# A change to a kernel

A Trainium2 kernel in Tile for eight cores. Each change is traced through the code before it is run; then its result is given, and at the end why.

## The inputs

From the reference program:

~~~python
D_MODEL = 2048
BATCH = 1
SEQ = 256
DEPTH = 1
D_MIX = D_MODEL
A_HEADS = 4
A_HEAD_DIM = 128
A_VDIM = 2 * A_HEAD_DIM
A_WIDTH = A_HEADS * A_VDIM
Q_BLOCK = 128
M_HEADS = 4
M_QK_DIM = 128
M_VDIM = 256
M_WIDTH = M_HEADS * M_VDIM
M_CHUNK = 128
CONV_K = 4
GATE_CAP = 15.0
D_FF = 256 * ((8 * D_MODEL // 3 + 255) // 256)
EPS = 1e-6
SPLIT_SIZES = [
    A_HEADS * 2 * A_HEAD_DIM,
    A_HEADS * 2 * A_HEAD_DIM,
    A_WIDTH,
    M_HEADS * M_QK_DIM,
    M_HEADS * M_QK_DIM,
    M_WIDTH,
    M_WIDTH,
    M_HEADS,
    M_HEADS,
]
N_IN = sum(SPLIT_SIZES)
kernel_name = 'hymba_style_diffattn_mlstm_macaron'
_drawn_inputs = setup_float32
def setup_float32(seed: int = 0) -> dict:
    key = jax.random.key(0)
    ks = jax.random.split(key, 24)
    f32 = jnp.float32
    def nrm(k, shape, scale):
        return jax.random.normal(k, shape, f32) * scale
    def gain(k, shape):
        return 1.0 + 0.02 * jax.random.normal(k, shape, f32)
    f_bias = jnp.linspace(3.0, 6.0, M_HEADS, dtype=f32)[None, :] + nrm(ks[13], (DEPTH, M_HEADS), 0.1)
    return {
        'x': nrm(ks[0], (BATCH, SEQ, D_MODEL), 1.0),
        'ffn1_norm': gain(ks[1], (DEPTH, D_MODEL)),
        'ffn1_w_gate': nrm(ks[2], (DEPTH, D_MODEL, D_FF), D_MODEL ** -0.5),
        'ffn1_w_up': nrm(ks[3], (DEPTH, D_MODEL, D_FF), D_MODEL ** -0.5),
        'ffn1_w_down': nrm(ks[4], (DEPTH, D_FF, D_MODEL), D_FF ** -0.5),
        'mix_norm': gain(ks[5], (DEPTH, D_MODEL)),
        'w_in': nrm(ks[6], (DEPTH, D_MODEL, N_IN), D_MODEL ** -0.5),
        'lam_q1': nrm(ks[7], (DEPTH, A_HEAD_DIM), 0.1),
        'lam_k1': nrm(ks[8], (DEPTH, A_HEAD_DIM), 0.1),
        'lam_q2': nrm(ks[9], (DEPTH, A_HEAD_DIM), 0.1),
        'lam_k2': nrm(ks[10], (DEPTH, A_HEAD_DIM), 0.1),
        'attn_head_norm': gain(ks[11], (DEPTH, A_HEADS, A_VDIM)),
        'conv_w': nrm(ks[12], (DEPTH, CONV_K, 1, 2 * M_HEADS * M_QK_DIM), CONV_K ** -0.5),
        'conv_b': nrm(ks[14], (DEPTH, 2 * M_HEADS * M_QK_DIM), 0.01),
        'b_igate': nrm(ks[15], (DEPTH, M_HEADS), 0.1),
        'b_fgate': f_bias,
        'mlstm_head_norm': gain(ks[16], (DEPTH, M_HEADS, M_VDIM)),
        'w_out': nrm(ks[17], (DEPTH, D_MIX, D_MODEL), D_MIX ** -0.5),
        'ffn2_norm': gain(ks[18], (DEPTH, D_MODEL)),
        'ffn2_w_gate': nrm(ks[19], (DEPTH, D_MODEL, D_FF), D_MODEL ** -0.5),
        'ffn2_w_up': nrm(ks[20], (DEPTH, D_MODEL, D_FF), D_MODEL ** -0.5),
        'ffn2_w_down': nrm(ks[21], (DEPTH, D_FF, D_MODEL), D_FF ** -0.5),
        'final_norm': gain(ks[22], (D_MODEL,)),
    }
def setup_float32(seed=0):
    import zlib
    import numpy as np
    out = dict(_drawn_inputs(seed))
    spreads = {}
    factors = {'ffn1_norm': 5.133,
     'mix_norm': 2.869,
     'lam_k1': 3.802,
     'lam_q2': 3.709,
     'attn_head_norm': 142.518,
     'conv_b': 64.0,
     'b_igate': 200.0,
     'mlstm_head_norm': 188.994,
     'ffn2_norm': 28.343,
     'final_norm': 22.564}
    for name, (base, spread) in spreads.items():
        noise = np.random.default_rng([zlib.crc32(name.encode()), seed]).standard_normal(out[name].shape)
        drawn = base * np.exp(spread * noise) if base else spread * noise
        out[name] = __import__('jax').numpy.asarray(drawn.astype(out[name].dtype))
    for name, factor in factors.items():
        out[name] = (out[name] * factor).astype(out[name].dtype)
    return out
def setup_inputs():
    return {k: jnp.asarray(v).astype(jnp.bfloat16) for k, v in setup_float32(0).items()}
~~~

## The kernel

This version passes the check below. Parts that the changes do not touch are left out, as marked.

~~~python
import numpy as np
import concourse.bass as bass
from concourse import mybir
BF = mybir.dt.bfloat16
F32 = mybir.dt.float32
F16 = mybir.dt.float16
AF = mybir.ActivationFunctionType
OP = mybir.AluOpType
AX = mybir.AxisListType
ALL8 = ("core_a", "core_b", "hbm")
HEAD = ("core_b", "hbm")
def input_shard_spec():
# ... lines 13 to 26 left out
def kernel(tc, ins, outs):
    nc = tc.nc
    PE, V, S, P = nc.tensor, nc.vector, nc.scalar, nc.gpsimd
    out = outs[0]
    EPS = 1e-6
    D = 2048
    NEG = -1.0e30
    SC = 128.0 ** -0.5
    LAM_INIT = 0.2
    HSC = 1.0 / 16
    XSC = 1.0 / 16
    SYNC_DEP = mybir.DependencyInfo(mybir.DependencyClass.Sync, mybir.DependencyReason.DATA)
    table = np.zeros((8, 128, 12), np.float32)
# ... lines 40 to 45 left out
    with (
        tc.sbuf_pool(name="one", bufs=1) as one,
        tc.sbuf_pool(name="wrk", bufs=2) as wrk,
        tc.psum_pool(name="acc", bufs=4) as accp,
        tc.psum_pool(name="mx", bufs=4) as mxp,
    ):
        def acc(shape, dt=F32):
# ... lines 53 to 58 stand in the diff
            if len(stream) >= depth:
# ... lines 60 to 79 stand in the diff
            for a in range(2):
                nc.sync.dma_start(
                    out=xin[a][:, cq * 1024:(cq + 1) * 1024],
                    in_=xsrc[:, a, cq * 1024:(cq + 1) * 1024])
        xload(0)
# ... lines 85 to 99 left out
        WA1, WB1 = gu_tiles()
# ... lines 101 to 110 left out
        flags = one.tile([128, 12], F32, name="flags")
# ... lines 112 to 117 left out
        wload(wd1[0:64, 5, :], wd1s[640:704, :])
        wi = ins["w_in"][0].rearrange("(k p) c -> p k c", p=128)
        WT = one.tile([128, 16, 512], BF, name="WT")
        WV = one.tile([128, 16, 264], BF, name="WV")
        off0 = nc.s_assert_within(hh * 128 * (2 - tt) + tt * 3072, 0, 3456)
# ... lines 123 to 135 stand in the diff
        maskT = one.tile([128, 128], F32, name="maskT")
        maskN = one.tile([128, 128], BF, name="maskN")
        def sel(t, init, op, fill, cm, st):
            P.memset(t[:], init)
# ... lines 140 to 146 left out
        onesf = one.tile([128, 128], F32, name="onesf")
# ... lines 148 to 150 left out
        negbig = one.tile([128, 128], F32, name="negbig")
        V.memset(negbig[:], NEG)
        epst = one.tile([128, 1], F32, name="epst")
        V.memset(epst[:], EPS)
        epsx = one.tile([128, 1], F32, name="epsx")
# ... lines 156 to 175 left out
        RB = [one.tile([128, 8, 256], F16, name="RB%d" % a) for a in range(2)]
        XS = [[one.tile([128, 256], BF if s else F16, name="XS%d%d" % (s, a)) for a in range(2)] for s in range(2)]
        XG0 = [one.tile([128, 8, 256], F16, name="XG0%d" % a) for a in range(2)]
        XF = [one.tile([128, 8, 258], BF, name="XF%d" % a) for a in range(2)]
        XG = [[t[:] for t in XG0], [t[:, :, 0:256] for t in XF]]
        SS = [[one.tile([1, 128], F32, name="SS%d%d" % (s, a)) for a in range(2)] for s in range(2)]
        SG = [[one.tile([8, 128], F32, name="SG%d%d" % (s, a)) for a in range(2)] for s in range(2)]
        YS = [one.tile([128, 256], BF, name="YS%d" % a) for a in range(2)]
        YG = [t[:].bitcast(BF) for t in RB]
        HS = [[one.tile([128, 256], BF, name="HS%d%d" % (a, g)) for g in range(2)]
# ... lines 186 to 191 left out
        shared = [t[:] for t in (*RB, *XG0, *XF, *SG[0], *SG[1])] + [HG[a][g] for a in range(2) for g in (2, 3)]
        with tc.collective(replica_groups=[list(range(8))], shared_outs=shared, sems=24) as cc:
            sem_iter = iter(cc.sems)
            def gather(dst, src, pat="R p f -> S p R f", whole=None, kind="repeat"):
# ... lines 196 to 205 stand in the diff
            V.tensor_copy(g1[:], pA[:])
            xT = one.tile([128, 16, 256], F16, name="xT", tag="xT")
            def transposes(kg):
                pt = mx([128, 2, 256], BF)
                for kk in range(2):
                    for a in range(2):
                        k = kg * 2 + kk
                        PE.transpose(pt[:, kk, a * 128:(a + 1) * 128], xin[a][:, k * 128:(k + 1) * 128], identb[:])
# ... lines 214 to 237 stand in the diff
                    PE.matmul(pr[:], lhsT=onesf[:], rhs=dg[:], start=True, stop=True)
                    V.tensor_copy(Rb1[:, a * 128:(a + 1) * 128], pr[:])
            def silu_mul(hdst, pg, pu, R, shape, tagx, sc=1.0):
# ... lines 241 to 251 stand in the diff
                for i in range(2):
# ... lines 253 to 259 stand in the diff
                    for j in range(2):
# ... lines 261 to 301 stand in the diff
                for j in range(5):
                    yield wload(wd2[:, j * 8:(j + 1) * 8, :], wd2s[j * 128:(j + 1) * 128, :, :])
                wd2h = wd2s[640:704].rearrange("q (i b) c -> q b i c", b=2)
                yield wload(wd2[0:64, 40:44, :], wd2h[:, 0])
                yield wload(wd2[64:128, 40:44, :], wd2h[:, 1])
            loads2 = load_2()
            def release(n, inst):
                for i in range(n):
                    d = next(loads2, None)
                    if d is not None and i == 0:
                        tc.add_manual_dep(d.ins, inst.ins.name, SYNC_DEP, reason="after exchange")
# ... lines 313 to 334 left out
            nlam = one.tile([128, 1], F32, name="nlam")
# ... lines 336 to 343 left out
            yA = one.tile([128, 2], F32, name="yA")
            V.tensor_scalar(out=yA[:], in0=pb[:, 4:6], scalar1=flags[:, 0:1], scalar2=1.0 - LAM_INIT, op0=OP.mult, op1=OP.mult)
            yB = one.tile([128, 2], F32, name="yB")
# ... lines 347 to 351 left out
            def down1(a, q0):
                ta = slice(a * 128, (a + 1) * 128)
# ... lines 354 to 371 left out
            def send_x(s, a, psrc, scale, gcol):
                ta = slice(a * 128, (a + 1) * 128)
                V.scalar_tensor_tensor(out=XR[:, :, ta], in0=psrc, scalar=scale, in1=XR[:, :, ta], op0=OP.mult, op1=OP.add)
                V.tensor_tensor(out=XS[s][a][:].rearrange("p (i t) -> p i t", i=2), in0=XR[:, :, ta],
                                in1=pb[:, gcol:gcol + 2].unsqueeze(2).to_broadcast([128, 2, 128]), op=OP.mult)
# ... lines 377 to 388 stand in the diff
                if nat:
                    PE.matmul(pr[:, 128:129], lhsT=SG[s][a][:], rhs=onesf[0:8, 0:1], start=True, stop=True)
# ... lines 391 to 420 stand in the diff
            for a in range(2):
                V.memset(Vt[a][:, 256:257], 1.0)
            CN = one.tile([128, 257], BF, name="CN")
# ... lines 424 to 467 stand in the diff
                V.tensor_scalar(out=th[:], in0=e2[:], scalar1=-30.0, scalar2=15.0, op0=OP.mult, op1=OP.add)
# ... lines 469 to 479 stand in the diff
                cm = sc1(a, "cm", 2)
                V.tensor_copy(cm[:], pcm[:])
                u = sc1(a, "u")
# ... lines 483 to 489 stand in the diff
                        PE.matmul(pc[:, c, :], lhsT=dgw[:, c * 4 + j, :], rhs=T4[:, c, a * 128 + j:a * 128 + j + 128], start=(j == 0), stop=(j == 3))
# ... lines 491 to 497 stand in the diff
                        diag = kb == a
                        o = pS[:, c, kb * 128:(kb + 1) * 128]
# ... lines 500 to 664 stand in the diff
                    pt = acc([128, 2, 2, 128])
                    for j in range(2):
                        for i in range(2):
                            for k in range(16):
                                PE.matmul(pt[:, i, j, :], lhsT=W[:, k, i, j * 128:(j + 1) * 128], rhs=xk(k), start=(k == 0), stop=(k == 15))
                    silu_mul(HS[a][g][:].rearrange("p (j t) -> p j t", j=2), pt[:, 0], pt[:, 1], R2, [128, 2, 128], "")
                    gather(HG[a][g], HS[a][g][:])
                pt = acc([128, 2, 128])
# ... lines 673 to 681 stand in the diff
                    PE.transpose(pxn[:, i, :], XR[:, i, a * 128:(a + 1) * 128], identf[:])
                xn = one.tile([128, 256], F32, name="xn%d" % a)
                S.copy(xn[:], pxn[:].rearrange("p i t -> p (i t)"))
                pd = acc([128, 256])
# ... lines 686 to 698 left out
                S.activation(jf[:], x3[:], AF.Square, accum_out=sq3[:])
                V.tensor_copy(FS[a][:, 256:257], sq3[:])
                V.tensor_tensor(out=FS[a][:, 257:258], in0=sq3[:], in1=FS[a][:, 256:257], op=OP.subtract)
                gather(FG[a][:], FS[a][:])
# ... lines 703 to 718 stand in the diff
~~~

## The check

Each version is built for the chip and then run in the instruction-level simulator with its race detector on. The run must end, and the outputs must be finite and agree with the reference within bounds. A version can fail by a data race, a semaphore race, a deadlock, NaN or inf, wrong values, a read of memory that it has not written, or a refusal by the build. The simulator fills memory that was never written with NaN and refuses most reads of bytes that still belong to an earlier tile. Tile gives a tile its slot at its first write; tiles of one tag take their slots in the order in which the code first writes them, while other ready work may be reordered; a deadlock over slots is found when the kernel is built.

## Change 1, to the kernel above

~~~diff
--- before.py
+++ after.py
@@ -53,6 +53,9 @@
             return accp.tile(shape, dt, name="acc", tag="acc")
         def mx(shape, dt=F32):
             return mxp.tile(shape, dt, name="mx", tag="mx")
+        ET = mybir.EngineType
+        region = tc.manual_schedule(engines={ET.PE, ET.DVE, ET.Activation, ET.SP, ET.Pool})
+        region.__enter__()
         stream = []
         def wload(dst, src, depth=3):
             d = nc.sync.dma_start(out=dst, in_=src)
@@ -60,20 +63,12 @@
                 tc.add_manual_dep(d.ins, stream[-depth].ins.name, SYNC_DEP, reason="pace")
             stream.append(d)
             return d
-        ORDER = mybir.DependencyInfo(mybir.DependencyClass.NoSync, mybir.DependencyReason.DATA)
-        def table(n, after=None):
-            t = S.add_instruction(mybir.InstLoadActFuncSet(name=nc.get_next_instruction_name(), act_func_set_id=n, ins=[], outs=[]))
-            t = getattr(t, "ins", t)
-            if after is not None:
-                tc.add_manual_dep(t, after.ins.name, ORDER, reason="table")
-            return t
-        def behind(i, t):
-            tc.add_manual_dep(i.ins, t.name, ORDER, reason="table")
-            return i
+        def table(n):
+            S.add_instruction(mybir.InstLoadActFuncSet(name=nc.get_next_instruction_name(), act_func_set_id=n, ins=[], outs=[]))
         LNEXP, SILU = 6, 18
         stgA = one.tile([16, 128], BF, name="stgA")
         nc.scalar.dma_start(out=stgA[:], in_=ins["ffn1_norm"][0].rearrange("(k i) -> k i", i=128))
-        t0 = table(LNEXP)
+        table(LNEXP)
         xin = [one.tile([128, D], BF, name="xin%d" % a, tag="xa%d" % a) for a in range(2)]
         xsrc = ins["x"][0].rearrange("(a p) c -> p a c", p=128)
         def xload(cq):
@@ -123,13 +118,14 @@
         off1 = nc.s_assert_within(hh * 128 * (2 - tt) + tt * 3456 + 128, 0, 3968)
         off2 = hh * 256 + tt * 4096 + 1024
         off4 = hh * 256 + tt * 2048 + 2048
-        wload(WT[:, :, 0:128], wi[:, :, bass.ds(off0, 128)])
-        wload(WT[:, :, 128:256], wi[:, :, bass.ds(off1, 128)])
-        for k in range(0, 16, 8):
-            wload(WT[:, k:k + 8, 256:512], wi[:, k:k + 8, bass.ds(off2, 256)])
         for k in range(0, 16, 8):
             wload(WV[:, k:k + 8, 0:256], wi[:, k:k + 8, bass.ds(off4, 256)])
         wload(WV[:, :, 256:264], wi[:, :, 6144:6152])
+        for k in range(0, 16, 8):
+            wload(WT[:, k:k + 8, 0:128], wi[:, k:k + 8, bass.ds(off0, 128)])
+            wload(WT[:, k:k + 8, 128:256], wi[:, k:k + 8, bass.ds(off1, 128)])
+        for k in range(0, 16, 8):
+            wload(WT[:, k:k + 8, 256:512], wi[:, k:k + 8, bass.ds(off2, 256)])
         identb = one.tile([128, 128], BF, name="identb")
         identf = one.tile([128, 128], F32, name="identf")
         tri = one.tile([128, 128], F32, name="tri")
@@ -196,10 +192,12 @@
                 s = next(sem_iter)
                 n = cc.remote_dma_broadcast_einops(dst, src, remote_sem=s, **{kind: pat})
                 cc.wait_inc(s, n, acquire=[whole if whole is not None else dst])
-            MS = tc.manual_schedule
-            ET = mybir.EngineType
-            start_region = MS(engines={ET.PE, ET.DVE, ET.Activation})
-            start_region.__enter__()
+            def warm(n, w=256, rhs=None):
+                for _ in range(n):
+                    pw = mx([128, w])
+                    PE.matmul(pw[:], lhsT=identb[:], rhs=rhs if rhs is not None else WV[:, 0, 0:256],
+                              start=True, stop=True)
+            warm(16, 128, identb[:])
             pA = mx([128, 16], BF)
             PE.transpose(pA[:, :], stgA[:], identb[0:16, 0:16])
             g1 = one.tile([128, 16], F32, name="g1")
@@ -214,24 +212,24 @@
                 V.tensor_tensor(out=xT[:, kg * 2, :], in0=pt[:, 0, :], in1=g1[:, kg * 2:kg * 2 + 1].to_broadcast([128, 256]), op=OP.mult)
                 S.activation(xT[:, kg * 2 + 1, :], pt[:, 1, :], AF.Identity, scale=g1[:, kg * 2 + 1:kg * 2 + 2])
             Rb1 = one.tile([128, 256], F32, name="Rb1")
+            ss4 = one.tile([128, 2, 2], F32, name="ss4")
+            def square(q, a):
+                junk = wrk.tile([128, 1024], BF, name="junk", tag="E1", bufs=1)
+                S.activation(junk[:], xin[a][:, q * 1024:(q + 1) * 1024], AF.Square, accum_out=ss4[:, a, q:q + 1])
             def x_stats():
-                ss4 = one.tile([128, 2, 2], F32, name="ss4")
-                for q in range(2):
-                    for a in range(2):
-                        junk = wrk.tile([128, 1024], BF, name="junk", tag="E1", bufs=1)
-                        S.activation(junk[:], xin[a][:, q * 1024:(q + 1) * 1024], AF.Square, accum_out=ss4[:, a, q:q + 1])
                 ssx = one.tile([128, 2], F32, name="ssx")
                 V.tensor_tensor(out=ssx[:], in0=ss4[:, :, 0], in1=ss4[:, :, 1], op=OP.add)
                 lnx = one.tile([128, 2], F32, name="lnx")
-                behind(S.activation(lnx[:], ssx[:], AF.Ln, scale=1.0 / D, bias=epst[:]), t0)
+                S.activation(lnx[:], ssx[:], AF.Ln, scale=1.0 / D, bias=epst[:])
                 rx = one.tile([128, 2], F32, name="rx")
-                rxi = S.activation(rx[:], lnx[:], AF.Exp, scale=-0.5)
+                S.activation(rx[:], lnx[:], AF.Exp, scale=-0.5)
+                table(SILU)
                 dgs = []
                 for a in range(2):
                     dg = wrk.tile([128, 128], F32, name="dg", tag="dg")
                     V.tensor_scalar(out=dg[:], in0=identf[:], scalar1=rx[:, a:a + 1], scalar2=None, op0=OP.mult)
                     dgs.append(dg)
-                return table(SILU, rxi), dgs
+                return dgs
             def x_rows(dgs):
                 for a, dg in enumerate(dgs):
                     pr = mx([128, 128])
@@ -241,11 +239,10 @@
                 gp = wrk.tile(shape, F32, name="gp", tag="gp" + tagx)
                 V.tensor_tensor(out=gp[:], in0=pg, in1=R, op=OP.mult)
                 e = wrk.tile(shape, F32, name="e", tag="e" + tagx)
-                act = S.activation(e[:], gp[:], AF.Silu)
+                S.activation(e[:], gp[:], AF.Silu)
                 gu = wrk.tile(shape, F32, name="gu", tag="gp" + tagx)
                 V.scalar_tensor_tensor(out=gu[:], in0=pu, scalar=sc, in1=R, op0=OP.mult, op1=OP.mult)
                 V.tensor_tensor(out=hdst, in0=gu[:], in1=e[:], op=OP.mult)
-                return act
             hT = one.tile([128, 6, 256], F16, name="hT")
             V.memset(hT[64:128, 5, :], 0.0)
             def gu_mm(pt, W, c0, k, xk, f0=0, n=256):
@@ -253,7 +250,7 @@
                     PE.matmul(pt[:, i, f0:f0 + n], lhsT=W[:, k, i, c0:c0 + 128], rhs=xk,
                               start=(k == 0 and i == 0), stop=(k == 15), skip_group_check=True)
             def ffn1_evac(j, pt):
-                return silu_mul(hT[:, j, :], pt[:, 0, :], pt[:, 1, :], Rb1[:], [128, 256], "", HSC)
+                silu_mul(hT[:, j, :], pt[:, 0, :], pt[:, 1, :], Rb1[:], [128, 256], "", HSC)
             pts = [acc([128, 2, 256]) for _ in range(2)]
             def first_tiles(k0, k1):
                 for k in range(k0, k1):
@@ -261,41 +258,53 @@
                         gu_mm(pts[j], WA1, j * 128, k, xT[:, k, :])
             for kg in range(4):
                 transposes(kg)
+            square(0, 0)
             first_tiles(0, 4)
+            square(0, 1)
             for kg in range(4, 8):
                 transposes(kg)
                 first_tiles(2 * kg - 4, 2 * kg - 2)
-            t1, dgs = x_stats()
+            square(1, 0)
+            square(1, 1)
+            dgs = x_stats()
             first_tiles(12, 16)
+            p5 = acc([128, 256])
+            p2 = acc([128, 2, 256])
+            def half_tile(k0, k1):
+                for k in range(k0, k1):
+                    for i in range(2):
+                        PE.matmul(p5[i * 64:(i + 1) * 64, :], lhsT=WB1[:, k, i, 384:448], rhs=xT[:, k, :],
+                                  start=(k == 0), stop=(k == 15), skip_group_check=True)
+            def tile_b(j, pt, k0, k1):
+                for k in range(k0, k1):
+                    gu_mm(pt, WB1, (j - 2) * 128, k, xT[:, k, :])
+            half_tile(0, 4)
+            tile_b(2, p2, 0, 4)
             x_rows(dgs)
-            start_region.__exit__(None, None, None)
-            pe_region = MS(engines={ET.PE})
-            pe_region.__enter__()
-            behind(ffn1_evac(0, pts[0]), t1)
+            ffn1_evac(0, pts[0])
             ffn1_evac(1, pts[1])
-            p5 = acc([128, 256])
-            for k in range(16):
-                for i in range(2):
-                    PE.matmul(p5[i * 64:(i + 1) * 64, :], lhsT=WB1[:, k, i, 384:448], rhs=xT[:, k, :],
-                              start=(k == 0), stop=(k == 15), skip_group_check=True)
+            half_tile(4, 8)
+            tile_b(2, p2, 4, 8)
+            p3 = acc([128, 2, 256])
+            tile_b(3, p3, 0, 8)
+            p4 = acc([128, 2, 256])
+            tile_b(4, p4, 0, 8)
+            half_tile(8, 12)
+            for j, pt in ((2, p2), (3, p3), (4, p4)):
+                tile_b(j, pt, 8, 12)
+            half_tile(12, 16)
             silu_mul(hT[0:64, 5, :], p5[0:64, :], p5[64:128, :], Rb1[0:64, :], [64, 256], "h", HSC)
-            p2 = acc([128, 2, 256])
-            for k in range(16):
-                gu_mm(p2, WB1, 0, k, xT[:, k, :])
-            ffn1_evac(2, p2)
-            for j in (3, 4):
-                p34 = acc([128, 2, 256])
-                for k in range(16):
-                    gu_mm(p34, WB1, (j - 2) * 128, k, xT[:, k, :])
-                last = ffn1_evac(j, p34)
-            t2 = table(LNEXP, last)
+            for j, pt in ((2, p2), (3, p3), (4, p4)):
+                tile_b(j, pt, 12, 16)
+                ffn1_evac(j, pt)
+            table(LNEXP)
             wo = one.tile([128, 16, 256], BF, name="wo", tag="xT")
             wos = ins["w_out"][0].rearrange("(k p) c -> p k c", p=128)
-            for k in range(0, 16, 8):
-                wload(wo[:, k:k + 8, :], wos[:, k:k + 8, :])
             WA2, WB2 = gu_tiles()
             wd2 = one.tile([128, 44, 256], BF, name="wd2", tag="wd")
             def load_2():
+                for k in range(0, 16, 8):
+                    yield wload(wo[:, k:k + 8, :], wos[:, k:k + 8, :])
                 yield from load_a(WA2, gate2, up2, 0, 16, 8)
                 yield from load_b(WB2, gate2, up2)
                 wd2s = ins["ffn2_w_down"][0].rearrange("(r q) c -> q r c", r=8)
@@ -377,12 +386,14 @@
                 gather(XG[s][a], XS[s][a][:])
                 sq = wrk.tile([128, 2, 128], BF, name="sq", tag="sq")
                 S.activation(sq[:], XR[:, :, ta], AF.Square)
+                return sq
+            def send_stats(s, a, sq):
                 ps = mx([1, 128])
                 for i in range(2):
                     PE.matmul(ps[:], lhsT=onesb[:], rhs=sq[:, i, :], start=(i == 0), stop=(i == 1))
                 S.copy(SS[s][a][:], ps[:])
                 gather(SG[s][a][:], SS[s][a][:], "R o t -> S (R o) t")
-            def recv_stats(s, a, nat, first=None):
+            def recv_stats(s, a, nat):
                 pr = mx([128, 129])
                 PE.matmul(pr[:, 0:128], lhsT=onesf[0:8, :], rhs=SG[s][a][:], start=True, stop=True)
                 n = 128
@@ -391,30 +402,26 @@
                     n = 129
                 ln = wrk.tile([128, 129], F32, name="lnr", tag="lnr")
                 q = XSC * XSC if s == 0 else 1.0
-                li = S.activation(ln[:, 0:n], pr[:, 0:n], AF.Ln, scale=q / D, bias=epsx[:] if s == 0 else epst[:])
-                if first is not None:
-                    behind(li, first)
+                S.activation(ln[:, 0:n], pr[:, 0:n], AF.Ln, scale=q / D, bias=epsx[:] if s == 0 else epst[:])
                 Rb = one.tile([128, 129], F32, name="Rb%d%d" % (s, a))
-                return Rb, S.activation(Rb[:, 0:n], ln[:, 0:n], AF.Exp, scale=-0.5)
-            def warm(n):
-                for _ in range(n):
-                    pw = mx([128, 512])
-                    PE.matmul(pw[:], lhsT=identb[:], rhs=wo[:, 0:2, :].rearrange("p k c -> p (k c)"), start=True, stop=True)
+                S.activation(Rb[:, 0:n], ln[:, 0:n], AF.Exp, scale=-0.5)
+                return Rb
             def sum1(a):
                 pS = acc([128, 2, 128])
                 for r in range(8):
                     PE.matmul(pS[:].rearrange("p i t -> p (i t)"), lhsT=identb[:], rhs=RB[a][:, r, :], start=(r == 0), stop=(r == 7))
-                send_x(0, a, pS[:], 0.5 / HSC, 0)
+                return send_x(0, a, pS[:], 0.5 / HSC, 0)
             for a, q0 in ((0, 0), (0, 2), (1, 0)):
                 for _ in down1(a, q0):
                     pass
             dn = down1(1, 2)
             next(dn)
             next(dn)
-            sum1(0)
+            sq0 = sum1(0)
             for _ in dn:
                 pass
-            warm(10)
+            send_stats(0, 0, sq0)
+            warm(12)
             T4 = one.tile([128, 4, 259], F16, name="T4")
             V.memset(T4[:, :, 0:3], 0.0)
             Vt = [one.tile([128, 257], F16, name="Vt%d" % a) for a in range(2)]
@@ -424,44 +431,28 @@
             m1 = one.tile([128, 1], F32, name="m1")
             Yg = [None, None]
             gates = [None, None]
-            def w_in(a):
-                xg = XG[0][a]
-                def xk(k):
-                    return xg[:, k // 2, (k % 2) * 128:(k % 2 + 1) * 128]
-                pV = acc([128, 264])
+            def sc1(a, nm, w=1):
+                return one.tile([128, w], F32, name="%s_%d" % (nm, a))
+            G = [{}, {}]
+            def xk(a, k):
+                return XG[0][a][:, k // 2, (k % 2) * 128:(k % 2 + 1) * 128]
+            def pv(a):
+                G[a]["pV"] = pV = acc([128, 264])
                 for k in range(16):
-                    mm = PE.matmul(pV[:], lhsT=xk(k), rhs=WV[:, k, :], start=(k == 0), stop=(k == 15))
+                    mm = PE.matmul(pV[:], lhsT=xk(a, k), rhs=WV[:, k, :], start=(k == 0), stop=(k == 15))
                     if k == 0:
-                        release(4 if a == 0 else 99, mm)
-                    if k % 8 == 7:
-                        yield
-                Rb, _ = recv_stats(0, a, True, t2 if a == 0 else None)
+                        release(6 if a == 0 else 99, mm)
+            def gate(a):
+                Rb = recv_stats(0, a, True)
+                pV = G[a]["pV"]
                 g8 = wrk.tile([128, 8], F32, name="g8", tag="g8")
                 V.scalar_tensor_tensor(out=g8[:], in0=pV[:, 256:264], scalar=Rb[:, 128:129], in1=bc[:, 2:10], op0=OP.mult, op1=OP.add)
                 V.tensor_tensor(out=g8[:], in0=g8[:], in1=flags[:, 4:12], op=OP.mult)
-                g2 = one.tile([128, 2], F32, name="g2_%d" % a)
-                V.reduce_sum(g2[:], g8[:].rearrange("p (i h) -> p i h", i=2), axis=AX.X)
-                gates[a] = g2
-                gate_chain(a)
+                e2 = sc1(a, "e2", 2)
+                V.reduce_sum(e2[:], g8[:].rearrange("p (i h) -> p i h", i=2), axis=AX.X)
+                V.tensor_scalar(out=e2[:], in0=e2[:], scalar1=600.0, scalar2=-600.0, op0=OP.min, op1=OP.max)
+                S.activation(e2[:], e2[:], AF.Exp, scale=2.0 / 15.0)
                 S.activation(Vt[a][:, 0:256], pV[:, 0:256], AF.Identity, scale=Rb[:, 128:129])
-                yield
-                for h in range(2):
-                    pT = acc([128, 2, 128])
-                    for g in range(2):
-                        for k in range(16):
-                            PE.matmul(pT[:, g, :], lhsT=WT[:, k, (2 * h + g) * 128:(2 * h + g + 1) * 128], rhs=xk(k), start=(k == 0), stop=(k == 15))
-                            if k % 8 == 7:
-                                yield
-                    V.tensor_tensor(out=T4[:, 2 * h:2 * h + 2, 3 + a * 128:3 + (a + 1) * 128], in0=pT[:],
-                                    in1=Rb[:, 0:128].unsqueeze(1).to_broadcast([128, 2, 128]), op=OP.mult)
-                    yield
-            def sc1(a, nm, w=1):
-                return one.tile([128, w], F32, name="%s_%d" % (nm, a))
-            GS = [{}, {}]
-            def gate_chain(a):
-                e2 = sc1(a, "e2", 2)
-                V.tensor_scalar(out=e2[:], in0=gates[a][:], scalar1=600.0, scalar2=-600.0, op0=OP.min, op1=OP.max)
-                S.activation(e2[:], e2[:], AF.Exp, scale=2.0 / 15.0)
                 V.tensor_scalar(out=e2[:], in0=e2[:], scalar1=1.0, scalar2=None, op0=OP.add)
                 V.reciprocal(e2[:], e2[:])
                 th = sc1(a, "th", 2)
@@ -469,11 +460,17 @@
                 lnv = sc1(a, "lnv")
                 S.activation(lnv[:], th[:, 1:2], AF.Exp, scale=-1.0)
                 S.activation(lnv[:], lnv[:], AF.Ln, bias=1.0)
-                GS[a]["th"], GS[a]["lnv"] = th, lnv
-            def mixer(a):
-                ta = slice(3 + a * 128, 3 + (a + 1) * 128)
-                K = 128 * (a + 1)
-                th, lnv = GS[a]["th"], GS[a]["lnv"]
+                G[a].update(Rb=Rb, th=th, lnv=lnv)
+            def tproj(a, g, k0=0, k1=16):
+                if g % 2 == 0 and k0 == 0:
+                    G[a]["pT"] = acc([128, 2, 128])
+                for k in range(k0, k1):
+                    PE.matmul(G[a]["pT"][:, g % 2, :], lhsT=WT[:, k, g * 128:(g + 1) * 128], rhs=xk(a, k), start=(k == 0), stop=(k == 15))
+            def tevac(a, h):
+                V.tensor_tensor(out=T4[:, 2 * h:2 * h + 2, 3 + a * 128:3 + (a + 1) * 128], in0=G[a]["pT"][:],
+                                in1=G[a]["Rb"][:, 0:128].unsqueeze(1).to_broadcast([128, 2, 128]), op=OP.mult)
+            def cum(a):
+                th, lnv = G[a]["th"], G[a]["lnv"]
                 pcm = mx([128, 2])
                 PE.matmul(pcm[:, 0:1], lhsT=tri[:], rhs=lnv[:], start=True, stop=True)
                 PE.matmul(pcm[:, 1:2], lhsT=onesf[:], rhs=lnv[:], start=True, stop=True)
@@ -483,7 +480,33 @@
                 V.tensor_tensor(out=u[:], in0=th[:, 0:1], in1=cm[:, 0:1], op=OP.add)
                 du = wrk.tile([128, 128], F32, name="du", tag="du", bufs=1)
                 V.tensor_scalar(out=du[:], in0=identf[:], scalar1=u[:], scalar2=None, op0=OP.mult)
-                yield
+                G[a].update(cm=cm, u=u, du=du)
+            def decay(a):
+                cm, u = G[a]["cm"], G[a]["u"]
+                pU = mx([128, 128])
+                PE.matmul(pU[:], lhsT=onesf[:], rhs=G[a]["du"][:], start=True, stop=True)
+                Mb = one.tile([128, 128], F32, name="Mb%d" % a)
+                V.tensor_tensor_scan(out=Mb[:], data0=pU[:], data1=negbig[:], initial=(0.0 if a == 0 else m1[:]), op0=OP.max, op1=OP.max)
+                ar = wrk.tile([128, 128], F32, name="ar", tag="ar", bufs=1)
+                V.tensor_tensor(out=ar[:], in0=maskT[:], in1=Mb[:], op=OP.subtract)
+                Dm = wrk.tile([128, 128], F32, name="Dm", tag="Dm", bufs=1)
+                S.activation(Dm[:], ar[:], AF.Exp, bias=u[:])
+                mj = wrk.tile([128, 128], F32, name="mj", tag="mj", bufs=1)
+                mn = sc1(a, "mn")
+                V.scalar_tensor_tensor(out=mj[:], in0=Mb[:], scalar=1.0, in1=identf[:], op0=OP.mult, op1=OP.mult, accum_out=mn[:])
+                em = sc1(a, "em")
+                S.activation(em[:], mn[:], AF.Exp, scale=-1.0, bias=cm[:, 0:1])
+                G[a].update(Dm=Dm, em=em)
+                if a == 0:
+                    V.tensor_tensor(out=m1[:], in0=Mb[:, 127:128], in1=cm[:, 1:2], op=OP.subtract)
+                    nM = sc1(a, "nM")
+                    V.tensor_scalar(out=nM[:], in0=Mb[:, 127:128], scalar1=-1.0, scalar2=None, op0=OP.mult)
+                    G[a]["ws"] = ws = sc1(a, "ws")
+                    S.activation(ws[:], u[:], AF.Exp, bias=nM[:])
+                else:
+                    G[a]["gM"] = gM = wrk.tile([128, 128], F32, name="gM", tag="gM", bufs=1)
+                    S.activation(gM[:], Mb[:], AF.Exp, scale=-1.0, bias=m1[:])
+            def conv(a):
                 pc = mx([128, 2, 128])
                 for c in range(2):
                     for j in range(4):
@@ -491,7 +514,45 @@
                 z = wrk.tile([128, 2, 128], F32, name="z", tag="z", bufs=1)
                 V.tensor_tensor(out=z[:], in0=pc[:], in1=pb[:, 16:18].unsqueeze(2).to_broadcast([128, 2, 128]), op=OP.add)
                 V.tensor_scalar(out=z[:], in0=z[:], scalar1=-80.0, scalar2=None, op0=OP.max)
-                yield
+                ez = wrk.tile([128, 2, 128], F32, name="ez", tag="ez", bufs=1)
+                S.activation(ez[:], z[:], AF.Exp, scale=-1.0)
+                S.activation(ez[:], ez[:], AF.Ln, bias=1.0)
+                S.activation(ez[:], ez[:], AF.Exp, scale=-1.0)
+                G[a]["z"], G[a]["ez"] = z, ez
+            def qk_mul(a):
+                G[a]["qk"] = qk = one.tile([128, 2, 128], BF, name="qk%d" % a)
+                V.tensor_tensor(out=qk[:], in0=G[a]["z"][:], in1=G[a]["ez"][:], op=OP.mult)
+            def mscore(a):
+                qk = G[a]["qk"]
+                pK = mx([128, 128])
+                PE.matmul(pK[:], lhsT=qk[:, 1, :], rhs=qk[:, 0, :], start=True, stop=True)
+                G[a]["sw"] = sw = wrk.tile([128, 128], BF, name="sw", tag="sw", bufs=1)
+                V.scalar_tensor_tensor(out=sw[:], in0=pK[:], scalar=SC, in1=G[a]["Dm"][:], op0=OP.mult, op1=OP.mult)
+                if a == 0:
+                    pk = mx([128, 128], BF)
+                    PE.transpose(pk[:], qk[:, 1, :], identb[:])
+                    G[a]["kn"] = kn = wrk.tile([128, 128], BF, name="kn", tag="kn", bufs=1)
+                    S.activation(kn[:], pk[:], AF.Identity, scale=G[a]["ws"][:])
+                else:
+                    G[a]["qg"] = qg = wrk.tile([128, 128], BF, name="qg", tag="qg", bufs=1)
+                    V.scalar_tensor_tensor(out=qg[:], in0=qk[:, 0, :], scalar=SC, in1=G[a]["gM"][:], op0=OP.mult, op1=OP.mult)
+            def state():
+                pC = mx([128, 257])
+                PE.matmul(pC[:], lhsT=G[0]["kn"][:], rhs=Vt[0][:], start=True, stop=True)
+                S.copy(CN[:], pC[:])
+            def mread(a):
+                G[a]["pN"] = pN = acc([128, 257])
+                if a == 1:
+                    PE.matmul(pN[:], lhsT=G[a]["qg"][:], rhs=CN[:], start=True, stop=False)
+                PE.matmul(pN[:], lhsT=G[a]["sw"][:], rhs=Vt[a][:], start=(a == 0), stop=True)
+                G[a]["den"] = den = sc1(a, "den")
+                V.scalar_tensor_tensor(out=den[:], in0=pN[:, 256:257], scalar=-1.0, in1=G[a]["em"][:], op0=OP.mult, op1=OP.max)
+                V.tensor_tensor(out=den[:], in0=pN[:, 256:257], in1=den[:], op=OP.max)
+                V.reciprocal(den[:], den[:])
+                V.tensor_tensor(out=den[:], in0=den[:], in1=flags[:, 1:2], op=OP.mult)
+            def scores(a):
+                ta = slice(3 + a * 128, 3 + (a + 1) * 128)
+                K = 128 * (a + 1)
                 pS = mx([128, 2, K])
                 for c in range(2):
                     for kb in range(a + 1):
@@ -500,165 +561,138 @@
                         PE.matmul(o, lhsT=T4[:, c, ta], rhs=T4[:, 2 + c, 3 + kb * 128:3 + (kb + 1) * 128], start=True, stop=not diag)
                         if diag:
                             PE.matmul(o, lhsT=identb[:], rhs=maskN[:], start=False, stop=True)
-                pU = mx([128, 128])
-                PE.matmul(pU[:], lhsT=onesf[:], rhs=du[:], start=True, stop=True)
-                yield
-                ez = wrk.tile([128, 2, 128], F32, name="ez", tag="ez", bufs=1)
-                S.activation(ez[:], z[:], AF.Exp, scale=-1.0)
-                S.activation(ez[:], ez[:], AF.Ln, bias=1.0)
-                S.activation(ez[:], ez[:], AF.Exp, scale=-1.0)
-                mxs = sc1(a, "mxs", 2)
-                V.reduce_max(mxs[:], pS[:], axis=AX.X)
                 nm = sc1(a, "nm", 2)
-                V.tensor_scalar(out=nm[:], in0=mxs[:], scalar1=-SC, scalar2=None, op0=OP.mult)
-                E = wrk.tile([128, 2, K], F32, name="E", tag="E%d" % a, bufs=1)
+                V.reduce_max(nm[:], pS[:], axis=AX.X)
+                V.tensor_scalar(out=nm[:], in0=nm[:], scalar1=-SC, scalar2=None, op0=OP.mult)
+                E = wrk.tile([128, 2, K], F16, name="E", tag="E%d" % a, bufs=1)
                 sm = sc1(a, "sm", 2)
                 for c in range(2):
                     S.activation(E[:, c, :], pS[:, c, :], AF.Exp, scale=SC, bias=nm[:, c:c + 1], accum_out=sm[:, c:c + 1])
-                Mb = one.tile([128, 128], F32, name="Mb%d" % a)
-                V.tensor_tensor_scan(out=Mb[:], data0=pU[:], data1=negbig[:], initial=(0.0 if a == 0 else m1[:]), op0=OP.max, op1=OP.max)
-                ar = wrk.tile([128, 128], F32, name="ar", tag="ar", bufs=1)
-                V.tensor_tensor(out=ar[:], in0=maskT[:], in1=Mb[:], op=OP.subtract)
-                Dm = wrk.tile([128, 128], F32, name="Dm", tag="Dm", bufs=1)
-                S.activation(Dm[:], ar[:], AF.Exp, bias=u[:])
-                qk = one.tile([128, 2, 128], BF, name="qk%d" % a)
-                V.tensor_tensor(out=qk[:], in0=z[:], in1=ez[:], op=OP.mult)
-                if a == 0:
-                    V.tensor_tensor(out=m1[:], in0=Mb[:, 127:128], in1=cm[:, 1:2], op=OP.subtract)
+                G[a]["E"], G[a]["sm"] = E, sm
+            def out_gate(a):
+                ta = slice(3 + a * 128, 3 + (a + 1) * 128)
+                G[a]["eo"] = eo = wrk.tile([128, 2, 128], F32, name="eo", tag="eo", bufs=1)
+                V.tensor_scalar(out=eo[:], in0=T4[:, 2:4, ta], scalar1=-80.0, scalar2=None, op0=OP.max)
+                S.activation(eo[:], eo[:], AF.Exp, scale=-1.0)
+                S.activation(eo[:], eo[:], AF.Ln, bias=1.0)
+                S.activation(eo[:], eo[:], AF.Exp, scale=-1.0)
+            def out_gain(a):
+                eo = G[a]["eo"]
+                for i in range(2):
+                    V.tensor_scalar(out=eo[:, i, :], in0=eo[:, i, :], scalar1=yB[:, i:i + 1], scalar2=yA[:, i:i + 1], op0=OP.mult, op1=OP.add)
+            def weights(a):
+                E, sm = G[a]["E"], G[a]["sm"]
                 rs = sc1(a, "rs", 2)
                 V.reciprocal(rs[:], sm[:])
-                s2 = sc1(a, "s2")
-                V.tensor_tensor(out=s2[:], in0=rs[:, 1:2], in1=nlam[:], op=OP.mult)
-                V.tensor_scalar(out=E[:, 1, :], in0=E[:, 1, :], scalar1=s2[:], scalar2=None, op0=OP.mult)
-                wb = wrk.tile([128, K], BF, name="wb", tag="wb%d" % a, bufs=1)
-                V.scalar_tensor_tensor(out=wb[:], in0=E[:, 0, :], scalar=rs[:, 0:1], in1=E[:, 1, :], op0=OP.mult, op1=OP.add)
-                yield
-                pK = mx([128, 128])
-                PE.matmul(pK[:], lhsT=qk[:, 1, :], rhs=qk[:, 0, :], start=True, stop=True)
-                sw = wrk.tile([128, 128], BF, name="sw", tag="sw", bufs=1)
-                V.scalar_tensor_tensor(out=sw[:], in0=pK[:], scalar=SC, in1=Dm[:], op0=OP.mult, op1=OP.mult)
-                if a == 1:
-                    gM = wrk.tile([128, 128], F32, name="gM", tag="gM", bufs=1)
-                    S.activation(gM[:], Mb[:], AF.Exp, scale=-1.0, bias=m1[:])
-                    qg = wrk.tile([128, 128], BF, name="qg", tag="qg", bufs=1)
-                    V.scalar_tensor_tensor(out=qg[:], in0=qk[:, 0, :], scalar=SC, in1=gM[:], op0=OP.mult, op1=OP.mult)
-                if a == 0:
-                    nM = sc1(a, "nM")
-                    V.tensor_scalar(out=nM[:], in0=Mb[:, 127:128], scalar1=-1.0, scalar2=None, op0=OP.mult)
-                    ws = sc1(a, "ws")
-                    S.activation(ws[:], u[:], AF.Exp, bias=nM[:])
-                    pk = mx([128, 128], BF)
-                    PE.transpose(pk[:], qk[:, 1, :], identb[:])
-                    kn = wrk.tile([128, 128], BF, name="kn", tag="kn", bufs=1)
-                    S.activation(kn[:], pk[:], AF.Identity, scale=ws[:])
-                    pC = mx([128, 257])
-                    PE.matmul(pC[:], lhsT=kn[:], rhs=Vt[0][:], start=True, stop=True)
-                    S.copy(CN[:], pC[:])
-                yield
-                pw = mx([128, a + 1, 128], BF)
+                dw = wrk.tile([128, 2, 128], F16, name="dw", tag="dw", bufs=1)
+                V.tensor_scalar(out=dw[:, 0, :], in0=identb[:], scalar1=rs[:, 0:1], scalar2=None, op0=OP.mult)
+                V.tensor_scalar(out=dw[:, 1, :], in0=identb[:], scalar1=rs[:, 1:2], scalar2=nlam[:], op0=OP.mult, op1=OP.mult)
+                pw = mx([128, a + 1, 128])
                 for kb in range(a + 1):
-                    PE.transpose(pw[:, kb, :], wb[:, kb * 128:(kb + 1) * 128], identb[:])
-                wT = wrk.tile([128, a + 1, 128], BF, name="wT", tag="wT%d" % a, bufs=1)
+                    for c in range(2):
+                        PE.matmul(pw[:, kb, :], lhsT=E[:, c, kb * 128:(kb + 1) * 128], rhs=dw[:, c, :], start=(c == 0), stop=(c == 1))
+                G[a]["wT"] = wT = wrk.tile([128, a + 1, 128], F16, name="wT", tag="wT%d" % a, bufs=1)
                 S.copy(wT[:], pw[:])
-                pN = mx([128, 257])
-                if a == 1:
-                    PE.matmul(pN[:], lhsT=qg[:], rhs=CN[:], start=True, stop=False)
-                PE.matmul(pN[:], lhsT=sw[:], rhs=Vt[a][:], start=(a == 0), stop=True)
-                mj = wrk.tile([128, 128], F32, name="mj", tag="mj", bufs=1)
-                mn = sc1(a, "mn")
-                V.scalar_tensor_tensor(out=mj[:], in0=Mb[:], scalar=1.0, in1=identf[:], op0=OP.mult, op1=OP.mult, accum_out=mn[:])
-                em = sc1(a, "em")
-                S.activation(em[:], mn[:], AF.Exp, scale=-1.0, bias=cm[:, 0:1])
-                den = sc1(a, "den")
-                V.scalar_tensor_tensor(out=den[:], in0=pN[:, 256:257], scalar=-1.0, in1=em[:], op0=OP.mult, op1=OP.max)
-                V.tensor_tensor(out=den[:], in0=pN[:, 256:257], in1=den[:], op=OP.max)
-                V.reciprocal(den[:], den[:])
-                V.tensor_tensor(out=den[:], in0=den[:], in1=flags[:, 1:2], op=OP.mult)
-                yield
+            def attend(a):
+                wT = G[a]["wT"]
                 pO = mx([128, 256])
                 for kb in range(a + 1):
                     PE.matmul(pO[:], lhsT=wT[:, kb, :], rhs=Vt[kb][:, 0:256], start=(kb == 0), stop=(kb == a))
                 yn = wrk.tile([128, 256], F32, name="yn", tag="yn", bufs=1)
                 V.tensor_scalar(out=yn[:], in0=pO[:], scalar1=flags[:, 0:1], scalar2=None, op0=OP.mult)
-                yb = wrk.tile([128, 256], BF, name="yb", tag="yb")
-                V.scalar_tensor_tensor(out=yb[:], in0=pN[:, 0:256], scalar=den[:], in1=yn[:], op0=OP.mult, op1=OP.add)
+                G[a]["yb"] = yb = wrk.tile([128, 256], BF, name="yb", tag="yb")
+                V.scalar_tensor_tensor(out=yb[:], in0=G[a]["pN"][:, 0:256], scalar=G[a]["den"][:], in1=yn[:], op0=OP.mult, op1=OP.add)
                 ss = sc1(a, "ss")
                 jk = wrk.tile([128, 256], BF, name="jk", tag="jk")
                 S.activation(jk[:], yb[:], AF.Square, accum_out=ss[:])
                 S.activation(ss[:], ss[:], AF.Ln, scale=1.0 / 256, bias=epst[:])
                 S.activation(ss[:], ss[:], AF.Exp, scale=-0.5)
-                dr = wrk.tile([128, 128], BF, name="dr", tag="dr")
+                G[a]["dr"] = dr = wrk.tile([128, 128], BF, name="dr", tag="dr")
                 V.tensor_scalar(out=dr[:], in0=identb[:], scalar1=ss[:], scalar2=None, op0=OP.mult)
-                eo = wrk.tile([128, 2, 128], F32, name="eo", tag="eo", bufs=1)
-                V.tensor_scalar(out=eo[:], in0=T4[:, 2:4, ta], scalar1=-80.0, scalar2=None, op0=OP.max)
-                S.activation(eo[:], eo[:], AF.Exp, scale=-1.0)
-                S.activation(eo[:], eo[:], AF.Ln, bias=1.0)
-                S.activation(eo[:], eo[:], AF.Exp, scale=-1.0)
-                for i in range(2):
-                    V.tensor_scalar(out=eo[:, i, :], in0=eo[:, i, :], scalar1=yB[:, i:i + 1], scalar2=yA[:, i:i + 1], op0=OP.mult, op1=OP.add)
-                yield
+            def send_y(a):
                 py = mx([128, 2, 128])
                 for i in range(2):
-                    PE.matmul(py[:, i, :], lhsT=yb[:, i * 128:(i + 1) * 128], rhs=dr[:], start=True, stop=True)
-                V.tensor_tensor(out=YS[a][:].rearrange("p (i t) -> p i t", i=2), in0=py[:], in1=eo[:], op=OP.mult)
+                    PE.matmul(py[:, i, :], lhsT=G[a]["yb"][:, i * 128:(i + 1) * 128], rhs=G[a]["dr"][:], start=True, stop=True)
+                V.tensor_tensor(out=YS[a][:].rearrange("p (i t) -> p i t", i=2), in0=py[:], in1=G[a]["eo"][:], op=OP.mult)
                 gather(YG[a], YS[a][:])
-                yield
-            def w_out(a):
-                po = acc([128, 2, 128])
-                for i in range(2):
-                    for k in range(16):
-                        PE.matmul(po[:, i, :], lhsT=wo[:, k, i * 128:(i + 1) * 128],
-                                  rhs=YG[a][:, k // 2, (k % 2) * 128:(k % 2 + 1) * 128], start=(k == 0), stop=(k == 15))
-                    yield
-                send_x(1, a, po[:], 1.0, 2)
-                yield
-            def step(g, n=1):
-                for _ in range(n):
-                    next(g, None)
-            def drain(g):
-                for _ in g:
-                    pass
-            w0, w1 = w_in(0), w_in(1)
-            step(w0, 5)
-            sum1(1)
-            drain(w0)
-            m0 = mixer(0)
-            step(m0, 3)
-            step(w1, 3)
-            step(m0)
-            step(w1, 3)
-            step(m0)
-            step(w1, 2)
-            step(m0)
-            step(w1, 1)
-            step(m0)
-            step(w1, 1)
-            step(m0)
-            drain(w1)
-            m1g = mixer(1)
-            o0, o1 = w_out(0), w_out(1)
-            step(m1g, 3)
-            drain(m0)
-            step(m1g, 4)
-            step(o0)
-            step(m1g)
-            drain(o0)
-            drain(m1g)
-            warm(8)
-            drain(o1)
-            def ffn2_gu(a, tbl):
-                Rb, ri = recv_stats(1, a, False, tbl)
-                ts = table(SILU, ri)
+            def w_out(a, i):
+                if i == 0:
+                    G[a]["po"] = acc([128, 2, 128])
+                for k in range(16):
+                    PE.matmul(G[a]["po"][:, i, :], lhsT=wo[:, k, i * 128:(i + 1) * 128],
+                              rhs=YG[a][:, k // 2, (k % 2) * 128:(k % 2 + 1) * 128], start=(k == 0), stop=(k == 15))
+            pv(0)
+            gate(0)
+            tproj(0, 0)
+            sq1 = sum1(1)
+            cum(0)
+            tproj(0, 1)
+            tevac(0, 0)
+            decay(0)
+            send_stats(0, 1, sq1)
+            tproj(0, 2, 0, 8)
+            conv(0)
+            tproj(0, 2, 8, 16)
+            qk_mul(0)
+            tproj(0, 3, 0, 8)
+            mscore(0)
+            tproj(0, 3, 8, 16)
+            tevac(0, 1)
+            state()
+            mread(0)
+            scores(0)
+            out_gate(0)
+            pv(1)
+            out_gain(0)
+            weights(0)
+            gate(1)
+            tproj(1, 0, 0, 8)
+            attend(0)
+            tproj(1, 0, 8, 16)
+            cum(1)
+            tproj(1, 1)
+            tevac(1, 0)
+            decay(1)
+            send_y(0)
+            tproj(1, 2, 0, 8)
+            conv(1)
+            tproj(1, 2, 8, 16)
+            qk_mul(1)
+            tproj(1, 3, 0, 8)
+            mscore(1)
+            tproj(1, 3, 8, 16)
+            tevac(1, 1)
+            scores(1)
+            mread(1)
+            out_gate(1)
+            weights(1)
+            w_out(0, 0)
+            out_gain(1)
+            attend(1)
+            w_out(0, 1)
+            sq0 = send_x(1, 0, G[0]["po"][:], 1.0, 2)
+            send_y(1)
+            send_stats(1, 0, sq0)
+            warm(16)
+            w_out(1, 0)
+            w_out(1, 1)
+            sq1 = send_x(1, 1, G[1]["po"][:], 1.0, 2)
+            def ffn2_gu(a):
+                table(LNEXP)
+                Rb = recv_stats(1, a, False)
+                table(SILU)
                 xg = XG[1][a]
                 R2 = Rb[:, 0:128].unsqueeze(1).to_broadcast([128, 2, 128])
                 def xk(k):
                     return xg[:, k // 2, (k % 2) * 128:(k % 2 + 1) * 128]
+                if a == 0:
+                    send_stats(1, 1, sq1)
                 ph = acc([128, 128])
                 for k in range(16):
                     for i in range(2):
                         PE.matmul(ph[i * 64:(i + 1) * 64, :], lhsT=WB2[:, k, i, 384:448], rhs=xk(k),
                                   start=(k == 0), stop=(k == 15), skip_group_check=True)
-                behind(silu_mul(HS[a][3][:], ph[0:64, :], ph[64:128, :], Rb[0:64, 0:128], [64, 128], "h"), ts)
+                silu_mul(HS[a][3][:], ph[0:64, :], ph[64:128, :], Rb[0:64, 0:128], [64, 128], "h")
                 gather(HG[a][3][0:64, 1:9, :], HS[a][3][:], whole=HG[a][3])
                 gather(HG[a][3][64:128, 0:8, :], HS[a][3][:], whole=HG[a][3])
                 for g, (W, c0) in enumerate(((WA2, 0), (WB2, 0))):
@@ -673,9 +707,8 @@
                 for i in range(2):
                     for k in range(16):
                         PE.matmul(pt[:, i, :], lhsT=WB2[:, k, i, 256:384], rhs=xk(k), start=(k == 0), stop=(k == 15))
-                last = silu_mul(HS[a][2][:], pt[:, 0, :], pt[:, 1, :], Rb[:, 0:128], [128, 128], "h")
+                silu_mul(HS[a][2][:], pt[:, 0, :], pt[:, 1, :], Rb[:, 0:128], [128, 128], "h")
                 gather(HG[a][2], HS[a][2][:])
-                return last
             def ffn2_down(a):
                 pxn = mx([128, 2, 128])
                 for i in range(2):
@@ -703,16 +736,17 @@
             def final(a):
                 st = sc1(a, "fst")
                 V.reduce_sum(st[:], FG[a][:, :, 256:258], axis=AX.XY)
-                behind(S.activation(st[:], st[:], AF.Ln, scale=1.0 / D, bias=epst[:]), t5)
+                S.activation(st[:], st[:], AF.Ln, scale=1.0 / D, bias=epst[:])
                 S.activation(st[:], st[:], AF.Exp, scale=-0.5)
                 ot = one.tile([128, 8, 256], BF, name="ot%d" % a, tag="xa%d" % a)
                 V.tensor_scalar(out=ot[:], in0=FG[a][:, :, 0:256], scalar1=st[:], scalar2=None, op0=OP.mult)
                 nc.sync.dma_start(out=out[0, a * 128:(a + 1) * 128, 0:1024], in_=ot[:, 0:4, :].rearrange("p r c -> p (r c)"))
                 nc.scalar.dma_start(out=out[0, a * 128:(a + 1) * 128, 1024:2048], in_=ot[:, 4:8, :].rearrange("p r c -> p (r c)"))
-            ffn2_gu(0, None)
-            t5 = table(LNEXP, ffn2_gu(1, None))
+            ffn2_gu(0)
+            ffn2_gu(1)
+            table(LNEXP)
             ffn2_down(0)
             ffn2_down(1)
             final(0)
             final(1)
-            pe_region.__exit__(None, None, None)
+        region.__exit__(None, None, None)
~~~

### Trace

1. Hunks in the diff's order.
   - One `manual_schedule` region over PE, DVE, Activation, SP and Pool opens before the loads and closes after the collective block. The two old regions go.
   - `table` and `behind` lose their ordering edges.
   - WV is loaded before WT, and the WT loads are split over k.
   - `warm` moves up and reads `identb` or `WV` instead of `wo`.
   - The squares into `ss4` are spread out (tag `E1`).
   - The ffn1 tiles p5, p2, p3, p4 are interleaved (tag `acc`, four slots).
   - The `wo` loads move into `load_2`.
   - `send_stats` is split from `send_x` (tag `sq`, two slots).
   - The generators become functions that pass tiles through `G`. E, dw and wT are F16, and pN moves from `mx` to `acc`.
   - `ffn2_gu` and `final` are rewired.

2. Does anything in program order need a later instruction? With the queues in written order, a cycle needs a slot whose last reader is written after the new tile's first write.
   - `acc` in ffn1: pts[0], pts[1], p5 and p2 fill four slots. `ffn1_evac(0..1)` is written before `p3`'s first matmul, so p3 and p4 take those two slots.
   - At `tile_b(4, p4, 0, 8)` the live tiles are p5, p2, p3, p4, exactly four. All are evacuated before `down1`.
   - Mixer order: pV0, pT(0,0), pS1, pT(0,2), pN0, pV1, pT(1,0), pT(1,2), pN1, po0, po1.
   - pS1 comes while pT(0,0) is open and pV0 is already read by `gate(0)`. pN1 needs only pN0's slot even under strict rotation, and `attend(0)` has read pN0.
   - po0 is written with pN1 live, so two are in use. There is no cycle in `acc`.

3. `mx` and the single-slot `wrk` tags.
   - Each `mx` tile that a function fills (pt, pr, pcm, pU, pc, pK, pk, pC, pS, pw, pO, py, ps, pxn) is evacuated in the function that fills it. The `pw` of `warm` has no reader and ends at its matmul.
   - `du`: cum(0), decay(0), cum(1), decay(1). `Dm`: decay(0), mscore(0), then decay(1). `sw`: mscore(0), mread(0), mscore(1).
   - `eo`: out_gate(0), out_gain(0), send_y(0), and only then out_gate(1).
   - `sq`: at most two live; `send_stats(1, 1, sq1)` sits inside `ffn2_gu(0)`, after `sq1` is assigned.
   - `E1` is shared by the four junk tiles (2048 bytes) and E of half 1 (1024 bytes), far apart. These close too.

4. Do the accumulation groups survive the interleaving? On the Trainium skill's PSUM page, a starting matmul clears the written bits of its whole bank on the quadrants it writes.
   - p2, p3 and p4 each own a bank. `gu_mm` starts only at k=0, i=0; for i=1 at k=0 the bits are clear, so it overwrites. Later k values add.
   - p5 uses partitions 0-63 and 64-127, disjoint quadrants, so its two starts do not meet.
   - `tproj(0, 2, 0, 8)`, conv, `tproj(0, 2, 8, 16)`: g=2 finishes before g=3 starts in pT's bank, and conv uses another.
   - In `weights`, kb is outer and c inner, so kb=0 is complete when kb=1 starts. Bits are cleared, data is kept.

5. Who writes `wo` before `w_out` reads it? `load_2` yields the two `wo` loads first, and `release(6, mm)` in `pv(0)` draws six loads, so both are traced before `w_out(0, 0)`. The first also waits on `mm`, which is earlier. `wo` takes xT's slot, whose last readers are the ffn1 matmuls, written earlier. `warm` no longer reads `wo`; `WV[:, 0, 0:256]` is loaded from above. `pv(1)` draws the rest before the ffn2 weights are used.

6. The removed table edges: can an ACTIVATE meet the wrong set? Activation keeps its written order in the region. LNEXP precedes the squares, Ln and Exp; SILU follows Exp of `rx`; LNEXP follows the last ffn1 Silu. `ffn2_gu` loads LNEXP, runs the statistics, then loads SILU. `S.copy` in `send_stats(1, 1, sq1)` falls under SILU, but the ScalarE page puts copy in every set. A last LNEXP precedes `final`.

7. The new softmax path in numbers. `nm` is minus SC times the row maximum, so E is at most 1 and the sum lies between 1 and 256. `rs` is between 1/256 and 1, within F16. `pw[k,q]` = sum over c of E[q,c,k]·dw[q,c], with dw diagonal: rs0 for c=0, rs1·nlam for c=1. That equals the old `wb` transposed. Both operands are F16, pw is F32, and `wT` F16 meets `Vt` F16. The pointer scalars `rs` and `nlam` are both F32 here. The values hold.

8. Order of writes and reads in T4 and `G`.
   - conv(0), j=3, reads columns 3..130 of c=0,1; `tevac(0, 0)` wrote exactly these, and columns 0..2 were set to zero. conv(1) reads 128..258 after `tevac(1, 0)`.
   - `scores(0)` and `out_gate(0)` use c=2,3, after `tevac(0, 1)`.
   - `ws` and `m1` come from decay(0), before mscore(0) and decay(1). `kn` precedes `state`, and `CN` precedes mread(1). `em` precedes mread, `den` and `wT` precede attend.
   - `ss4` gets all four columns, (a,q) over 2×2, before `x_stats`.

9. Could a remote write hit a buffer still being read? YG[a] is RB[a] reinterpreted. A core sends y(a) only after XG[0][a] has come from all cores, and each core's XS[0][a] is computed from the pS that read RB[a]. So every read of RB[a] precedes. If FG reuses XF (those lines are left out), its send follows HG[a][2] from all cores, which follows that core's last matmul on XG[1][a]; the TensorE page says matmuls complete in program order. The aliases of HG for g=0,1 are in left-out lines and carry no verdict.

10. Semaphores and cores. Each gather still takes its own `next(sem_iter)`. The printed ones come to 4 XG, 4 SG, 2 YG, 10 HG and 2 FG, and their number does not change. All cores write the same sequence, and a wait for gather n needs only sends whose inputs precede it in the text, so in-order Pool or SP makes no cross-core cycle. The pacing dependency points to an earlier load.

11. Left over: space. `wb` (256 and 512 bytes) goes, `dw` (512) comes, E0 halves; no growth. No caller of the removed `behind`, `t0`, `t2` or `t5` remains in printed lines. How the builder takes a region that encloses the collective is not shown and counts for nothing here.

12. Weighing: no step ended in a failure. The riskiest new access is p4's first write into the fourth `acc` slot, with p5, p2 and p3 open; `ffn1_evac(1, pts[1])`, written before it, closes that. The forecast is that the version passes, with leftover doubt on unseen lines.

Verdict before the run: it passes the check (chance of passing: 80 in 100).

### Result

The version passed the check.

## Why change 1 passed

A near version read memory that it had not written, or went out of bounds:

~~~text
concourse.bass_interp.WorkerFailure: Worker process crashed during simulation: 1 (exit code 1), 2 (exit code 1), 3 (exit code 1), 4 (exit code 1), 5 (exit code 1), 6 (exit code 1), 7 (exit code 1), 8 (exit code 1)
Worker 1 raised RuntimeError: Attempt to read data for sbuf tensor wo_689 (id: 98) accessed memory that's potentially conflicting with
- xT_362 (line 205, id: 67)
(The other workers' errors are in this exception's `raised`, and on stderr.)
~~~

From that version to this one:

~~~diff
--- before.py
+++ after.py
@@ -193,8 +193,8 @@
                 n = cc.remote_dma_broadcast_einops(dst, src, remote_sem=s, **{kind: pat})
                 cc.wait_inc(s, n, acquire=[whole if whole is not None else dst])
-            def warm(n, w=512, rhs=None):
+            def warm(n, w=256, rhs=None):
                 for _ in range(n):
                     pw = mx([128, w])
-                    PE.matmul(pw[:], lhsT=identb[:], rhs=rhs if rhs is not None else wo[:, 0:2, :].rearrange("p k c -> p (k c)"),
+                    PE.matmul(pw[:], lhsT=identb[:], rhs=rhs if rhs is not None else WV[:, 0, 0:256],
                               start=True, stop=True)
             warm(16, 128, identb[:])
@@ -422,5 +422,5 @@
                 pass
             send_stats(0, 0, sq0)
-            warm(6)
+            warm(12)
             T4 = one.tile([128, 4, 259], F16, name="T4")
             V.memset(T4[:, :, 0:3], 0.0)
@@ -674,5 +674,5 @@
             send_y(1)
             send_stats(1, 0, sq0)
-            warm(8)
+            warm(16)
             w_out(1, 0)
             w_out(1, 1)
~~~

The place where the change could most easily have broken is the filler matmul in `warm`. The diff moves the two `wo` loads into `load_2`, and the first of them is issued only by `release(6 if a == 0 else 99, mm)` inside `pv(0)`. The first `warm` call after ffn1, `warm(12)`, stands in the text before `pv(0)`. Here it takes its default operand, `rhs if rhs is not None else WV[:, 0, 0:256]`. `WV` is filled by `wload(WV[:, k:k + 8, 0:256], ...)` near the top, in program order ahead of it.

The near version differs only in `warm`: its default operand is `wo[:, 0:2, :]`, with `warm(6)` at that place. `wo` has tag `xT`, the slot of the ffn1 input. By the check's own statement, a tile gets its slot at its first write, so at `warm(6)` `wo` had no written bytes and the slot still belonged to `xT`. The message says this: a read of `wo_689` conflicts with `xT_362`.

The message names the tiles, not the instruction; the first `warm` call after ffn1 is the likely reader. In the kernel before the change, the direct `wload(wo[:, k:k + 8, :], ...)` stood before `warm(10)` and protected the same read.

The later `w_out` reads of `wo` come after `pv(0)`, so they keep their order in this version.

On a chip. No chip run of this version is shown, and a pass in the simulator leaves that open.

The trace in hindsight. Step 5 decided it: "`warm` no longer reads `wo`; `WV[:, 0, 0:256]` is loaded from above", together with the two `wo` loads being drawn in `pv(0)` before `w_out(0, 0)`. 

Step 12 put the greatest risk on p4 in the `acc` slots, while the near run shows that the operand of `warm` was the place that fails.

The result settles, for the simulator, the doubt about the region that encloses the collective (step 11). Steps 2 and 9 touched left-out lines: the `acc` use of `down1`, and the aliases of FG and HG.

To carry over. When loads move into a generator that a later instruction releases, check every earlier reader of that tile, fillers with unread results included: with a shared tag, a read before the tile's first write touches the earlier tile's bytes.
